# A change to a kernel

A Trainium2 kernel in raw Bass. Each change is traced through the code before it is run; then its result is given, and at the end why.

## The inputs

From the reference program:

~~~python
D_MODEL = 1024
BATCH = 1
SEQ = 512
DEPTH = 2
MIX_WIDTH = D_MODEL
SSM_WIDTH = MIX_WIDTH // 2
POOL_WIDTH = MIX_WIDTH - SSM_WIDTH
SSM_GROUP = 16
SSM_GROUPS = SSM_WIDTH // SSM_GROUP
SSM_STATE = 64
POOL_WINDOWS = (2, 4, 8, 16)
POOL_GROUPS = 4
POOL_GROUP_WIDTH = POOL_WIDTH // POOL_GROUPS
PEER_HEADS = 8
PEER_N_KEYS = 128
PEER_N_EXPERTS = PEER_N_KEYS * PEER_N_KEYS
PEER_KEY_DIM = 256
PEER_HALF = PEER_KEY_DIM // 2
PEER_TOPK = 16
PEER_CHUNK = 128
RMS_EPS = 1e-6
DT_MIN = 1e-3
DT_MAX = 1e-1
kernel_name = 'hybrid_s5_pool_peer'
_drawn_inputs = setup_inputs
def setup_inputs(seed: int = 0) -> dict:
    key = jax.random.key(seed)
    ks = jax.random.split(key, 26)
    f32 = jnp.float32
    def nrm(k, shape, scale):
        return jax.random.normal(k, shape, f32) * scale
    def gain(k, shape):
        return 1.0 + 0.05 * jax.random.normal(k, shape, f32)
    nl, g, p, hh = DEPTH, SSM_GROUPS, SSM_STATE, SSM_GROUP
    x = jax.random.normal(ks[0], (BATCH, SEQ, D_MODEL), f32)
    norm_mix = gain(ks[1], (nl, D_MODEL))
    w_in = nrm(ks[2], (nl, D_MODEL, MIX_WIDTH), D_MODEL ** -0.5)
    a_re = -0.5 + 0.01 * jax.random.normal(ks[3], (nl, g, p), f32)
    a_im = math.pi * jnp.arange(p, dtype=f32) + 0.01 * jax.random.normal(ks[4], (nl, g, p), f32)
    log_dt = jax.random.uniform(ks[5], (nl, g), f32, math.log(DT_MIN), math.log(DT_MAX))
    b_re = nrm(ks[6], (nl, g, p, hh), (2 * hh) ** -0.5)
    b_im = nrm(ks[7], (nl, g, p, hh), (2 * hh) ** -0.5)
    c_re = nrm(ks[8], (nl, g, hh, p), (2 * p) ** -0.5)
    c_im = nrm(ks[9], (nl, g, hh, p), (2 * p) ** -0.5)
    d_skip = nrm(ks[10], (nl, g, hh), 1.0)
    w_glu = nrm(ks[11], (nl, SSM_WIDTH, SSM_WIDTH), SSM_WIDTH ** -0.5)
    b_glu = nrm(ks[12], (nl, SSM_WIDTH), 0.02)
    w_pool = nrm(ks[13], (nl, POOL_GROUPS, POOL_GROUP_WIDTH, POOL_GROUP_WIDTH), POOL_GROUP_WIDTH ** -0.5)
    pool_scale = gain(ks[14], (nl, POOL_WIDTH))
    g_out_ssm = gain(ks[15], (nl, SSM_WIDTH))
    g_out_pool = gain(ks[16], (nl, POOL_WIDTH))
    w_out = nrm(ks[17], (nl, MIX_WIDTH, D_MODEL), MIX_WIDTH ** -0.5)
    norm_ffn = gain(ks[18], (nl, D_MODEL))
    w_q = nrm(ks[19], (nl, D_MODEL, PEER_HEADS * PEER_KEY_DIM), D_MODEL ** -0.5)
    k1 = nrm(ks[20], (nl, PEER_N_KEYS, PEER_HALF), PEER_HALF ** -0.5)
    k2 = nrm(ks[21], (nl, PEER_N_KEYS, PEER_HALF), PEER_HALF ** -0.5)
    u_experts = nrm(ks[22], (nl, PEER_N_EXPERTS, D_MODEL), D_MODEL ** -0.5)
    v_experts = nrm(ks[23], (nl, PEER_N_EXPERTS, D_MODEL), PEER_HEADS ** -0.5)
    norm_final = gain(ks[24], (D_MODEL,))
    return {'x': x, 'norm_mix': norm_mix, 'w_in': w_in, 'a_re': a_re, 'a_im': a_im,
            'log_dt': log_dt, 'b_re': b_re, 'b_im': b_im, 'c_re': c_re, 'c_im': c_im,
            'd_skip': d_skip, 'w_glu': w_glu, 'b_glu': b_glu, 'w_pool': w_pool,
            'pool_scale': pool_scale, 'g_out_ssm': g_out_ssm, 'g_out_pool': g_out_pool,
            'w_out': w_out, 'norm_ffn': norm_ffn, 'w_q': w_q, 'k1': k1, 'k2': k2,
            'u_experts': u_experts, 'v_experts': v_experts, 'norm_final': norm_final}
def setup_inputs(seed=0):
    import zlib
    import numpy as np
    out = dict(_drawn_inputs(seed))
    spreads = {}
    factors = {'a_re': 8.0, 'b_glu': 3.921}
    for name, (base, spread) in spreads.items():
        noise = np.random.default_rng([zlib.crc32(name.encode()), seed]).standard_normal(out[name].shape)
        drawn = base * np.exp(spread * noise) if base else spread * noise
        out[name] = __import__('jax').numpy.asarray(drawn.astype(out[name].dtype))
    for name, factor in factors.items():
        out[name] = (out[name] * factor).astype(out[name].dtype)
    return out
~~~

## The kernel

This version passes the check below. Parts that the changes do not touch are left out, as marked.

~~~python
import math
from contextlib import ExitStack
import concourse.bass as bass
from concourse import mybir
F32 = mybir.dt.float32
I32 = mybir.dt.int32
U32 = mybir.dt.uint32
ALU = mybir.AluOpType
ACT = mybir.ActivationFunctionType
AX_X = mybir.AxisListType.X
P = 128
D = 1024
# ... lines 13 to 16 left out
KD = D // P
SSM = D // 2
CT = SSM // P
GROUP_CH = 16
STATE = 64
BLOCKS = (SSM // GROUP_CH) * STATE // P
BLOCK_CH = 2 * GROUP_CH
HALF = P // 2
WINDOWS = (2, 4, 8, 16)
HALO = 16
# ... lines 27 to 46 left out
LAM_RE, LAM_IM, LOG_DT = 0, BLOCKS, 2 * BLOCKS
G_MIX = 3 * BLOCKS
# ... lines 49 to 53 left out
PARAMS = G_POOL + CT
BC = BLOCKS * GROUP_CH
# ... lines 56 to 58 left out
def slot_plan():
    short = 0
    while (CHOICES - short * (SLOTS - 2)) % SLOTS:
# ... lines 62 to 77 left out
def build(nc, x, win, wout, wglu, wpool, wq, keys, params, bc, gffn, gfinal, uv, x_state, out):
    ctx = ExitStack()
    with ctx:
        def sb(name, shape, dt=F32):
            return ctx.enter_context(nc.sbuf_tensor(name, shape, dt))
        def sem(name):
            return ctx.enter_context(nc.semaphore(name))
# ... lines 85 to 89 left out
        par = sb("par", [P, PARAMS])
# ... lines 91 to 100 left out
        h_next = sb("h_next", [P, D])
        hT = sb("hT", [P, KD, P])
        uT = sb("uT", [P, CT, P])
        poolT = sb("poolT", [P, CT, HALO + P])
        work = sb("work", [P, 3 * D])
        tab_c = sb("tab_c", [P, BLOCKS, HALF])
        tab_s = sb("tab_s", [P, BLOCKS, HALF])
        bT = [sb("bT_re", [P, CT, P]), sb("bT_im", [P, CT, P])]
        cw = [sb("cw_re", [P, BLOCKS, BLOCK_CH]), sb("cw_im", [P, BLOCKS, BLOCK_CH])]
        state = sb("state", [P, 2, BLOCKS])
        small = sb("small", [P, 12, BLOCKS])
# ... lines 112 to 124 left out
        bank = ctx.enter_context(nc.psum_tensor("bank", [P, 4, 512], F32))
# ... lines 126 to 135 left out
        def q_part(head):
            flat = uT[:, :, :].rearrange("p a b -> p (a b)")
            return flat[:, 256 * (head % 2):256 * (head % 2 + 1)]
        final_in = sem("final_in")
        par_in = sem("par_in")
        bc_in = sem("bc_in")
# ... lines 142 to 149 left out
        dve_own = sem("dve_own")
# ... lines 151 to 163 left out
        acc_dve = sem("acc_dve")
        mix_done_sp = sem("mix_done_sp")
        final_sp = sem("final_sp")
        acc_free_pe = sem("acc_free_pe")
        out_sp = sem("out_sp")
        sq_dve = sem("sq_dve")
# ... lines 170 to 176 stand in the diff
        win_used_sp = sem("win_used_sp")
        projA_act = sem("projA_act")
        projB_act = sem("projB_act")
        halo_act = sem("halo_act")
        uT_pe = sem("uT_pe")
        uT_dve = sem("uT_dve")
# ... lines 183 to 206 left out
        score_free_pe = sem("score_free_pe")
        e_act = sem("e_act")
        e_dve = sem("e_dve")
        front_done_sp = sem("front_done_sp")
        xfront_free_sp = sem("xfront_free_sp")
        xpend_free_act = sem("xpend_free_act")
# ... lines 213 to 218 stand in the diff
        @block.sync
        def _(sp):
            def load_win(m, layer):
                sp.dma_start(win_sb[m % WIN_SLOTS], win[layer, m]).then_inc(win_in[m % WIN_SLOTS], 16)
            def loads(f, layer, first, begin=False):
# ... lines 224 to 243 stand in the diff
                    sp.dma_start(wpool_sb[:, :, :], wpool[layer]).then_inc(weights_in, 16)
                    sp.dma_start(keys_sb[:, :, :], keys[layer]).then_inc(weights_in, 16)
                    sp.dma_start(gffn_sb[:, :], gffn[layer]).then_inc(weights_in, 16)
                for m in range(WIN_SLOTS, KD):
                    sp.wait_ge(win_used_sp, 1)
                    sp.sem_inc(win_used_sp, -1)
                    load_win(m, layer)
                if first:
# ... lines 252 to 261 left out
            loads(0, 0, True, begin=True)
# ... lines 263 to 288 left out
        def _(pool):
# ... lines 290 to 298 left out
            def choices(a, b):
                for k in range(a, b):
                    if k % PAIR == 0:
                        pool.wait_ge(idx_pool, 1)
                        pool.sem_inc(idx_pool, -1)
                    if FREED[k]:
                        pool.wait_ge(slot_free_pool, FREED[k])
                        pool.sem_inc(slot_free_pool, -FREED[k])
                    if FREED_DVE[k]:
                        pool.wait_ge(slot_free_by_dve_pool, FREED_DVE[k])
                        pool.sem_inc(slot_free_by_dve_pool, -FREED_DVE[k])
                    nc.gpsimd.indirect_dma_start(
                        out=slots[SLOT_OF[k]][:, :], out_offset=None, in_=uv[:, :],
                        in_offset=bass.IndirectOffsetOnAxis(ap=rows_of[:, k:k + 1], axis=0),
                    ).then_inc(row_in[SLOT_OF[k]], 16)
            def step(more):
                if more:
# ... lines 316 to 353 left out
        def _(act):
            def choices(a, b):
                for k in range(a, b):
                    d = k % DOTS
                    if k % PAIR == 0:
                        act.wait_ge(gates_act, 1)
                        act.sem_inc(gates_act, -1)
                    act.wait_ge(dot_act, 1)
                    act.sem_inc(dot_act, -1)
                    nc.scalar.activation(gelu_sb[:, d:d + 1], dots[:, d:d + 1], ACT.Gelu).then_inc(act_own, 1)
                    act.wait_ge(act_own, 1)
                    act.sem_inc(act_own, -1)
                    nc.scalar.activation(dots[:, d:d + 1], gelu_sb[:, d:d + 1], ACT.Copy, scale=gates[:, k:k + 1]).then_inc(act_own, 1)
                    act.wait_ge(act_own, 1)
                    act.sem_inc(act_own, -1)
                    if k in DVE_SUMS:
                        act.sem_inc(scale_dve, 1)
                        continue
# ... lines 372 to 380 stand in the diff
                act.wait_ge(act_own, 1)
                act.sem_inc(act_own, -1)
                nc.scalar.activation(small[:, 4, :], small[:, 2, :], ACT.Sin, scale=0.5)
                nc.scalar.activation(small[:, 5, :], small[:, 2, :], ACT.Sin).then_inc(set_dve, 1)
            def square_x(f):
                act.wait_ge(x_in, 16 * (f + 1))
                nc.scalar.activation(h_next[:, :], x_front[:, :], ACT.Square, accum_out=stat[:, 2:3]).then_inc(sq_dve, 1)
            def keep_x():
                act.wait_ge(xpend_free_act, 1)
                act.sem_inc(xpend_free_act, -1)
                nc.scalar.activation(x_pend[:, :], x_front[:, :], ACT.Copy).then_inc(act_own, 1)
# ... lines 392 to 401 stand in the diff
            def ssm_input():
                act.wait_ge(projA_act, 1)
                act.sem_inc(projA_act, -1)
                nc.scalar.activation(uT[:, :, :], bank[:, 2, :].rearrange("p (a b) -> p a b", a=CT), ACT.Copy).then_inc(act_own, 1)
                act.wait_ge(act_own, 1)
                act.sem_inc(act_own, -1)
                act.sem_inc(uT_pe, 1)
                act.sem_inc(uT_dve, 1)
            def pool_input():
# ... lines 411 to 414 left out
                nc.scalar.activation(poolT[:, :, HALO:], bank[:, 3, :].rearrange("p (a b) -> p a b", a=CT), ACT.Copy).then_inc(act_own, 1)
# ... lines 416 to 419 left out
            def gelu_y():
                act.wait_ge(y_act, 1)
                act.sem_inc(y_act, -1)
                nc.scalar.activation(uT[:, :, :], uT[:, :, :], ACT.Gelu).then_inc(y1_pe, 1)
            def glu_gate():
                act.wait_ge(glu_act, 1)
                act.sem_inc(glu_act, -1)
                for n in range(CT):
                    last = nc.scalar.activation(piece(n * P, P), ff[:, 1, n * P:(n + 1) * P], ACT.Sigmoid,
                                                bias=par[:, B_GLU + n:B_GLU + n + 1])
                last.then_inc(sg_dve, 1)
            def square_mixed():
                act.wait_ge(xmid_act, 1)
                act.sem_inc(xmid_act, -1)
                nc.scalar.activation(h_next[:, :], x_front[:, :], ACT.Square, accum_out=stat[:, 10:11]).then_inc(sq_dve, 1)
            def h_turned():
                act.wait_ge(hT2_act, 1)
                act.sem_inc(hT2_act, -1)
                nc.scalar.activation(hT[:, :, :].rearrange("p a b -> p (a b)"),
                                     bank[:, 0:2, :].rearrange("p a b -> p (a b)"), ACT.Copy).then_inc(hT2_pe, 1)
            def query(h):
                act.wait_ge(q_act, 1)
                act.sem_inc(q_act, -1)
                nc.scalar.activation(q_part(h), bank[:, 2 + h % 2, 0:256], ACT.Copy).then_inc(qT_pe, 1)
# ... lines 444 to 447 left out
            def step(f, layer_f, first, more):
# ... lines 449 to 453 left out
                choices(4, 9)
                query(5)
                choices(9, 11)
                if more:
                    square_x(f)
                choices(11, 14)
# ... lines 460 to 467 stand in the diff
                exp_scores(3)
                if not more:
# ... lines 470 to 478 stand in the diff
                choices(43, 81)
                gelu_y()
                choices(81, 87)
                glu_gate()
                choices(87, 97)
                square_mixed()
# ... lines 485 to 492 left out
                choices(116, 117)
                exp_scores(0)
                choices(117, 121)
                query(3)
                choices(121, CHOICES)
            act.wait_ge(consts_act, 1)
# ... lines 499 to 506 stand in the diff
            glu_gate()
            square_mixed()
            h_turned()
            query(0)
            query(1)
            exp_scores(0)
# ... lines 513 to 522 left out
        def _(pe):
            def choices(a, b):
                for k in range(a, b):
                    if k == 0:
                        pe.wait_ge(acc_free_pe, 1)
                        pe.sem_inc(acc_free_pe, -1)
                    if k in DVE_SUMS:
                        continue
                    pe.wait_ge(diag_pe, 1)
                    pe.sem_inc(diag_pe, -1)
                    nc.tensor.matmul(acc[:, 0:512], diag[:, DIAG_OF[k], :], slots[SLOT_OF[k]][:, D:D + 512],
                                     start=k == 0, stop=k == CHOICES - 1, skip_group_check=True).then_inc(diag_free_act, 1)
                    nc.tensor.matmul(acc[:, 512:1024], diag[:, DIAG_OF[k], :], slots[SLOT_OF[k]][:, D + 512:2 * D],
                                     start=k == 0, stop=k == CHOICES - 1, skip_group_check=True).then_inc(slot_free_pool, 1)
                if b == CHOICES:
                    pe.drain().then_inc(acc_dve, 1)
            def turn_maps():
                pe.wait_ge(bd_pe, 1)
                pe.sem_inc(bd_pe, -1)
                for ri in range(2):
                    for q in range(CT):
                        last = nc.tensor.transpose(bank[:, ri, q * P:(q + 1) * P],
                                                   h_next[:, ri * 512 + q * P:ri * 512 + (q + 1) * P], ident[:, :])
                last.then_inc(bdT_dve, 1)
            def turn_x():
                pe.wait_ge(xn_pe, 1)
                pe.sem_inc(xn_pe, -1)
                for k in range(KD):
                    last = nc.tensor.transpose(bank[:, k // 4, (k % 4) * P:(k % 4 + 1) * P],
                                               h_next[:, k * P:(k + 1) * P], ident[:, :])
                last.then_inc(hTp_dve, 1)
            def project(f, m):
# ... lines 555 to 558 left out
                pe.wait_ge(win_in[m % WIN_SLOTS], (f * turns + m // WIN_SLOTS + 1) * 16)
                for k in range(KD):
                    last = nc.tensor.matmul(bank[:, 2 + m // CT, (m % CT) * P:(m % CT + 1) * P],
                                            win_sb[m % WIN_SLOTS][:, k, :], hT[:, k, :], start=k == 0, stop=k == KD - 1)
                    if k == 0 and m == CT:
                        last.then_inc(projA_act, 1)
                if m < KD - WIN_SLOTS:
# ... lines 566 to 573 stand in the diff
                    pe.sem_inc(poolT_pe, -1)
                else:
                    pe.wait_ge(bu_free_pe, 1)
                    pe.sem_inc(bu_free_pe, -1)
                for i in range(4):
                    for ri in range(2):
                        last = nc.tensor.matmul(bank[:, i, ri * P:(ri + 1) * P], bT[ri][32 * i:32 * i + 32, q, :],
                                                uT[32 * i:32 * i + 32, q, :], start=True, stop=True)
                last.then_inc(bu_dve, 1)
            def state_outputs(q):
# ... lines 584 to 586 left out
                for i in range(4):
                    for ri in range(2):
                        last = nc.tensor.matmul(ff[32 * i:32 * i + 32, 0, q * P:(q + 1) * P], cw[ri][:, 4 * q + i, :],
                                                work[:, a + ri * 512 + i * P:a + ri * 512 + (i + 1) * P],
                                                start=ri == 0, stop=ri == 1)
# ... lines 592 to 595 left out
            def glu(n):
# ... lines 597 to 599 left out
                for k in range(CT):
                    last = nc.tensor.matmul(ff[:, 1, n * P:(n + 1) * P], wglu_sb[:, k, n * P:(n + 1) * P], uT[:, k, :],
# ... lines 602 to 604 left out
            def mix_pools(layer, first):
                pe.wait_ge(pooled_pe, 1)
                pe.sem_inc(pooled_pe, -1)
                if first:
                    pe.wait_ge(weights_in, 16 * 4 * (layer + 1))
                for g in range(CT):
                    last = nc.tensor.matmul(bank[:, 0, g * P:(g + 1) * P], wpool_sb[:, g, :], hT[:, CT + g, :],
                                            start=True, stop=True)
                last.then_inc(poolmix_dve, 1)
            def project_out(half, n, layer, first):
                if half == 1 and n == 0:
                    pe.wait_ge(mixB_pe, 1)
                    pe.sem_inc(mixB_pe, -1)
                    if first:
                        pe.wait_ge(wout_in, 16 * (layer + 1))
                dst = bank[:, 2 + n, :] if half == 1 else ff[:, n, :]
                for k in range(CT):
                    last = nc.tensor.matmul(dst, hT[:, half * CT + k, :], wout_sb[:, half * CT + k, n * 512:(n + 1) * 512],
# ... lines 623 to 625 left out
            def sums():
                pe.wait_ge(mixA_pe, 1)
                pe.sem_inc(mixA_pe, -1)
                for half, a in ((0, 512), (1, 1536)):
                    for k in range(CT):
                        last = nc.tensor.matmul(bank[:, 1, half:half + 1], work[:, a + k * P:a + (k + 1) * P], ones[:, :],
                                                start=k == 0, stop=k == CT - 1)
                last.then_inc(sums_dve, 1)
            def turn_h():
                pe.wait_ge(h_pe, 1)
                pe.sem_inc(h_pe, -1)
                for k in range(KD):
                    last = nc.tensor.transpose(bank[:, k // 4, (k % 4) * P:(k % 4 + 1) * P],
                                               h_next[:, k * P:(k + 1) * P], ident[:, :])
                last.then_inc(hT2_act, 1)
            def query(h, half):
                for k in range(KD):
                    last = nc.tensor.matmul(bank[:, 2 + h % 2, half * P:(half + 1) * P],
                                            wq_sb[:, k, (2 * h + half) * P:(2 * h + half + 1) * P], hT[:, k, :],
# ... lines 645 to 647 left out
            def scores(h, begin=False):
                pe.wait_ge(qT_pe, 1)
                pe.sem_inc(qT_pe, -1)
                if not begin:
# ... lines 652 to 657 left out
            def step(f, layer_f, first, more):
                at = 0
                for h in range(4, HEADS):
                    c = 5 * (h - 4)
                    choices(at, c)
                    if h > 4:
                        scores(h - 1)
                    query(h, 0)
                    choices(c, c + 2)
# ... lines 667 to 690 stand in the diff
                    state_inputs(q)
                    choices(42 + 8 * q, 47 + 8 * q)
                    state_outputs(q - 1)
                    at = 47 + 8 * q
                choices(at, 77)
                state_outputs(3)
                choices(77, 82)
                mix_pools(layer_f, first)
# ... lines 699 to 702 left out
                project_out(1, 0, layer_f, first)
                choices(87, 89)
                project_out(1, 1, layer_f, first)
                choices(89, 91)
                sums()
                project_out(0, 0, layer_f, first)
                choices(91, 92)
                project_out(0, 1, layer_f, first)
# ... lines 711 to 713 left out
                if first:
                    pe.wait_ge(wq_in, 16 * (layer_f + 1))
# ... lines 716 to 733 left out
                query(3, 0)
                choices(117, 119)
                query(3, 1)
                choices(119, 122)
                scores(3)
                choices(122, CHOICES)
# ... lines 740 to 750 stand in the diff
            state_outputs(3)
            for n in range(CT):
                glu(n)
            mix_pools(0, True)
            project_out(1, 0, 0, True)
            project_out(1, 1, 0, True)
# ... lines 757 to 763 left out
            for h in range(4):
                query(h, 0)
                query(h, 1)
                scores(h, begin=h < 2)
# ... lines 768 to 775 left out
        def _(dve):
# ... lines 777 to 787 left out
            def choices(s, a, b):
                for k in range(a, b):
                    j = SLOT_OF[k]
                    dve.wait_ge(row_in[j], (s * TURNS[j] + TURN[k] + 1) * 16)
                    V.tensor_tensor_reduce(out=slots[j][:, 0:D], in0=slots[j][:, 0:D], in1=h_dot[:, :],
                                           scale=1.0, scalar=0.0, op0=ALU.mult, op1=ALU.add,
                                           accum_out=dots[:, k % DOTS:k % DOTS + 1]).then_inc(dot_act, 1)
                    if k - SUM_LAG in DVE_SUMS:
                        add_row(k - SUM_LAG)
# ... lines 797 to 803 left out
                dve.sem_inc(acc_dve, -1)
                tt(x_pend[:, :], x_pend[:, :], acc[:, :], ALU.add).then_inc(dve_own, 1)
                dve.wait_ge(dve_own, 1)
                dve.sem_inc(dve_own, -1)
                dve.sem_inc(acc_free_pe, 1)
            def handover():
# ... lines 810 to 818 stand in the diff
                tt(lr, lam_re, dt, ALU.mult)
                tt(th, lam_im, dt, ALU.mult).then_inc(dve_own, 1)
                dve.wait_ge(dve_own, 1)
                dve.sem_inc(dve_own, -1)
                V.tensor_scalar(t, th, 1.0 / (2 * math.pi), ROUND, ALU.mult, ALU.add).then_inc(dve_own, 1)
                dve.wait_ge(dve_own, 1)
# ... lines 825 to 827 left out
                dve.sem_inc(dve_own, -1)
                for part in (TWO_PI_1, TWO_PI_2, TWO_PI_3):
                    V.scalar_tensor_tensor(th, t, -part, th, ALU.mult, ALU.add).then_inc(dve_own, 1)
                    dve.wait_ge(dve_own, 1)
                    dve.sem_inc(dve_own, -1)
                V.tensor_scalar(th, th, PI_BELOW, -PI_BELOW, ALU.min, ALU.max).then_inc(dve_own, 1)
# ... lines 834 to 839 stand in the diff
                dve.wait_ge(dve_own, 1)
                dve.sem_inc(dve_own, -1)
                V.tensor_scalar(c1, c1, -2.0, 1.0, ALU.mult, ALU.add).then_inc(dve_own, 1)
                dve.wait_ge(dve_own, 1)
                dve.sem_inc(dve_own, -1)
                tt(ar, r, c1, ALU.mult)
                tt(ai, r, s1, ALU.mult).then_inc(dve_own, 1)
                dve.wait_ge(dve_own, 1)
                dve.sem_inc(dve_own, -1)
                tt(t, lam_re, lam_re, ALU.mult)
                tt(sh, lam_im, lam_im, ALU.mult).then_inc(dve_own, 1)
                dve.wait_ge(dve_own, 1)
                dve.sem_inc(dve_own, -1)
                tt(t, t, sh, ALU.add).then_inc(dve_own, 1)
# ... lines 854 to 856 left out
                V.tensor_scalar(ar, ar, 1.0, None, ALU.subtract).then_inc(dve_own, 1)
                dve.wait_ge(dve_own, 1)
                dve.sem_inc(dve_own, -1)
                tt(zr, ar, lam_re, ALU.mult)
                tt(sh, ai, lam_im, ALU.mult).then_inc(dve_own, 1)
                dve.wait_ge(dve_own, 1)
                dve.sem_inc(dve_own, -1)
                tt(zr, zr, sh, ALU.add).then_inc(dve_own, 1)
                dve.wait_ge(dve_own, 1)
                dve.sem_inc(dve_own, -1)
                tt(zi, ai, lam_re, ALU.mult)
                tt(sh, ar, lam_im, ALU.mult).then_inc(dve_own, 1)
                dve.wait_ge(dve_own, 1)
                dve.sem_inc(dve_own, -1)
                tt(zi, zi, sh, ALU.subtract).then_inc(dve_own, 1)
                dve.wait_ge(dve_own, 1)
                dve.sem_inc(dve_own, -1)
                tt(zr, zr, t, ALU.mult)
# ... lines 875 to 886 stand in the diff
                zib = zi.unsqueeze(2).broadcast_to([P, BLOCKS, GROUP_CH])
                V.memset(h_next[:, :], 0.0)
                V.memset(cw[0][:, :, :], 0.0)
                V.memset(cw[1][:, :, :], 0.0)
                for out_i, (p, q, op) in enumerate(((b_re, b_im, ALU.subtract), (b_im, b_re, ALU.add))):
                    tt(t1, p, zrb, ALU.mult)
# ... lines 893 to 898 left out
                        dve.wait_ge(dve_own, 1)
                        dve.sem_inc(dve_own, -1)
                dve.sem_inc(bd_pe, 1)
                for half in range(2):
                    rows, cols = slice(64 * half, 64 * half + 64), slice(16 * half, 16 * half + 16)
                    V.tensor_copy(cw[0][rows, :, cols], c_re[rows])
# ... lines 905 to 919 stand in the diff
                    tt(m2, tab_s[:, :, 0:n], sn, ALU.mult).then_inc(dve_own, 1)
                    dve.wait_ge(dve_own, 1)
                    dve.sem_inc(dve_own, -1)
                    tt(tab_c[:, :, n:2 * n], m1, m2, ALU.subtract).then_inc(dve_own, 1)
                    dve.wait_ge(dve_own, 1)
                    dve.sem_inc(dve_own, -1)
                    tt(m1, tab_c[:, :, 0:n], sn, ALU.mult)
                    tt(m2, tab_s[:, :, 0:n], cn, ALU.mult).then_inc(dve_own, 1)
                    dve.wait_ge(dve_own, 1)
                    dve.sem_inc(dve_own, -1)
                    tt(tab_s[:, :, n:2 * n], m1, m2, ALU.add).then_inc(dve_own, 1)
# ... lines 931 to 946 stand in the diff
                mean_square(2, 0, 1, D)
            def halo(first):
                if first:
                    V.memset(poolT[:, :, 0:HALO], 0.0).then_inc(dve_own, 1)
                    dve.wait_ge(dve_own, 1)
                    dve.sem_inc(dve_own, -1)
                else:
                    V.tensor_copy(poolT[:, :, 0:HALO], poolT[:, :, P:P + HALO]).then_inc(dve_own, 1)
                    dve.wait_ge(dve_own, 1)
                    dve.sem_inc(dve_own, -1)
                dve.sem_inc(halo_act, 1)
            def turned_x():
                dve.wait_ge(hTp_dve, 1)
                dve.sem_inc(hTp_dve, -1)
                gain = par[:, G_MIX:G_MIX + KD].unsqueeze(2).broadcast_to([P, KD, P])
                tt(hT[:, :, :], bank[:, 0:2, :].rearrange("p a (b c) -> p (a b) c", c=P), gain, ALU.mult).then_inc(hT_pe, 1)
            def tabs(q):
                return [t[:, 4 * q:4 * q + 4, :].unsqueeze(2).broadcast_to([P, 4, 2, HALF]) for t in (tab_c, tab_s)]
            def spaces(q):
                a = (q % 2) * D
                return piece(a, 4, 2, HALF), piece(2048, 4, 2, HALF), piece(a + 512, 4, 2, HALF), piece(2560, 4, 2, HALF)
            def scan(q, half):
                re, re_out, im, im_out = spaces(q)
                for i in range(4):
                    b = 4 * q + i
                    decay = small[:, 3, b:b + 1].broadcast_to([P, HALF])
                    V.tensor_tensor_scan(re_out[:, i, half, :], decay, re[:, i, half, :], state[:, 0, b:b + 1],
                                         ALU.mult, ALU.add)
                    last = V.tensor_tensor_scan(im_out[:, i, half, :], decay, im[:, i, half, :], state[:, 1, b:b + 1],
# ... lines 976 to 979 left out
            def turn_back(q):
# ... lines 981 to 988 left out
                A, B, C, E = spaces(q)
                tc, ts = tabs(q)
                re = bank[:, :, 0:P].rearrange("p i (h t) -> p i h t", h=2)
                im = bank[:, :, P:2 * P].rearrange("p i (h t) -> p i h t", h=2)
# ... lines 993 to 1000 left out
            def first_half(q):
                A, B, C, E = spaces(q)
# ... lines 1003 to 1007 left out
                c64, s64 = (t[:, 4 * q:4 * q + 4, HALF - 1] for t in (tab_c, tab_s))
                zr, zi = B[:, :, 0, HALF - 1], E[:, :, 0, HALF - 1]
                for n, (u, v) in enumerate(((zr, c64), (zi, s64), (zr, s64), (zi, c64))):
# ... lines 1011 to 1014 left out
                tt(state[:, 0, 4 * q:4 * q + 4], hand[:, 0, :], hand[:, 1, :], ALU.subtract)
                tt(state[:, 1, 4 * q:4 * q + 4], hand[:, 2, :], hand[:, 3, :], ALU.add).then_inc(dve_own, 1)
                dve.wait_ge(dve_own, 1)
                dve.sem_inc(dve_own, -1)
            def second_half(q):
                scan(q, 1)
                A, B, C, E = spaces(q)
# ... lines 1022 to 1026 left out
            def turn_forth(q):
                A, B, C, E = spaces(q)
# ... lines 1029 to 1038 left out
                V.tensor_copy(state[:, 0, 4 * q:4 * q + 4], A[:, :, 1, HALF - 1])
                V.tensor_copy(state[:, 1, 4 * q:4 * q + 4], C[:, :, 1, HALF - 1]).then_inc(dve_own, 1)
                dve.wait_ge(dve_own, 1)
                dve.sem_inc(dve_own, -1)
            def skip():
                tt(uT[:, :, :], uT[:, :, :], par[:, D_SKIP:D_SKIP + CT].unsqueeze(2).broadcast_to([P, CT, P]), ALU.mult).then_inc(dve_own, 1)
                dve.wait_ge(dve_own, 1)
                dve.sem_inc(dve_own, -1)
            def ssm_output():
                dve.wait_ge(y_dve, 1)
                dve.sem_inc(y_dve, -1)
                tt(uT[:, :, :], uT[:, :, :], ff[:, 0, :].rearrange("p (a b) -> p a b", a=CT), ALU.add).then_inc(y_act, 1)
            L = HALO + P
            sums = [poolT[:, :, :], piece(1024, CT, L), piece(1600, CT - 1, L), piece(2032, CT - 2, L), piece(2320, 1, L)]
# ... lines 1053 to 1061 left out
            def pooled(first):
                for n, w in enumerate(WINDOWS):
                    V.scalar_tensor_tensor(hT[:, CT + n, :], sums[n + 1][:, 0, HALO:], 1.0 / w, poolT[:, n, HALO:],
# ... lines 1065 to 1067 left out
                    if first:
# ... lines 1069 to 1071 left out
                        tt(hT[:, CT + n, 0:HALO], sums[n + 1][:, 0, HALO:2 * HALO], poolT[:, n, HALO:2 * HALO], ALU.subtract).then_inc(dve_own, 1)
# ... lines 1073 to 1075 left out
            def pool_output():
# ... lines 1077 to 1079 left out
                tt(yp, bank[:, 0, :].rearrange("p (a b) -> p a b", a=CT),
                   par[:, P_SCALE:P_SCALE + CT].unsqueeze(2).broadcast_to([P, CT, P]), ALU.mult).then_inc(dve_own, 1)
# ... lines 1082 to 1084 left out
                tt(hT[:, CT:2 * CT, :], yp, par[:, G_POOL:G_POOL + CT].unsqueeze(2).broadcast_to([P, CT, P]),
                   ALU.mult).then_inc(mixB_pe, 1)
            def gated():
                dve.wait_ge(sg_dve, 1)
                dve.sem_inc(sg_dve, -1)
                tt(uT[:, :, :], uT[:, :, :], piece(0, CT, P), ALU.mult).then_inc(dve_own, 1)
                dve.wait_ge(dve_own, 1)
                dve.sem_inc(dve_own, -1)
                tt(piece(512, CT, P), uT[:, :, :], uT[:, :, :], ALU.mult)
                tt(hT[:, 0:CT, :], uT[:, :, :], par[:, G_SSM:G_SSM + CT].unsqueeze(2).broadcast_to([P, CT, P]),
                   ALU.mult).then_inc(mixA_pe, 1)
            def head_squares():
                dve.wait_ge(sums_dve, 1)
                dve.sem_inc(sums_dve, -1)
                V.tensor_scalar(stat[:, 4:6], bank[:, 1, 0:2], 1.0 / SSM, EPS, ALU.mult, ALU.add).then_inc(dve_own, 1)
# ... lines 1100 to 1102 left out
            def residual():
# ... lines 1104 to 1111 left out
                V.scalar_tensor_tensor(x_front[:, :], bank[:, 2:4, :].rearrange("p a b -> p (a b)"), stat[:, 7:8],
# ... lines 1113 to 1117 left out
            def square_mixed(layer, first):
                if first:
# ... lines 1120 to 1123 left out
            def normed_mixed():
                dve.wait_ge(rstd_dve, 1)
                dve.sem_inc(rstd_dve, -1)
                V.scalar_tensor_tensor(h_next[:, :], x_front[:, :], stat[:, 9:10], gffn_sb[:, :], ALU.mult, ALU.mult).then_inc(dve_own, 1)
# ... lines 1128 to 1150 left out
            def top_pairs(h):
# ... lines 1152 to 1155 left out
                tt(piece(CAND, TOPK, TOPK), v16[:, 0, :].unsqueeze(2).broadcast_to([P, TOPK, TOPK]),
                   v16[:, 1, :].unsqueeze(1).broadcast_to([P, TOPK, TOPK]), ALU.add).then_inc(dve_own, 1)
# ... lines 1158 to 1172 left out
            def lookup(n, side):
# ... lines 1174 to 1188 left out
                tt(hot, digit_f.unsqueeze(2).broadcast_to([P, PAIR, TOPK]),
                   iota16[:, :].unsqueeze(1).broadcast_to([P, PAIR, TOPK]), ALU.is_equal).then_inc(dve_own, 1)
# ... lines 1191 to 1193 left out
                tt(hot4, hot4, ids.unsqueeze(2).broadcast_to([P, 2, TOPK, TOPK]), ALU.mult).then_inc(dve_own, 1)
# ... lines 1195 to 1216 left out
            def share_gates(n):
# ... lines 1218 to 1226 left out
                tt(g3, g3, hsum[:, :].unsqueeze(2).broadcast_to([P, 2, TOPK]), ALU.mult).then_inc(dve_own, 1)
# ... lines 1228 to 1247 left out
            def step(s, layer_s, f, layer_f, first, more):
# ... lines 1249 to 1260 left out
                if more:
# ... lines 1262 to 1267 left out
                top_keys(6)
                choices(s, 17, 18)
                second_ids(2, layer_s)
                share_gates(2)
                choices(s, 18, 19)
                top_pairs(6)
# ... lines 1274 to 1280 stand in the diff
                first_ids(3)
                choices(s, 25, 26)
                second_ids(3, layer_s)
                dve.sem_inc(front_done_sp, 1)
                choices(s, 26, 27)
                share_gates(3)
                if not more:
                    choices(s, 27, 60)
                    finished_tiles()
                    choices(s, 60, 66)
                    scale_finished()
# ... lines 1292 to 1303 stand in the diff
                    choices(s, c, c + 2)
                    first_half(q)
                    choices(s, c + 2, c + 4)
                    second_half(q)
                    choices(s, c + 4, c + 6)
                    turn_forth(q)
# ... lines 1310 to 1317 left out
                pooled(first)
# ... lines 1319 to 1327 left out
                square_mixed(layer_f, first)
# ... lines 1329 to 1341 left out
                second_ids(0, layer_f)
# ... lines 1343 to 1353 left out
            dve.sem_inc(consts_dve, -1)
            for n, w in enumerate(WINDOWS):
                V.tensor_scalar(invcnt[:, n, :], iota16[:, :], 1.0, float(w), ALU.add, ALU.min).then_inc(dve_own, 1)
                dve.wait_ge(dve_own, 1)
                dve.sem_inc(dve_own, -1)
            V.reciprocal(invcnt[:, :, :], invcnt[:, :, :]).then_inc(dve_own, 1)
# ... lines 1360 to 1368 stand in the diff
                second_half(q)
                turn_forth(q)
            skip()
            ssm_output()
            windows()
            pooled(True)
# ... lines 1375 to 1415 left out
def kernel(x, norm_mix, w_in, a_re, a_im, log_dt, b_re, b_im, c_re, c_im, d_skip, w_glu, b_glu, w_pool,
# ... lines 1417 to 1428 left out
    def states(a):
        return a.reshape(DEPTH, BLOCKS, P).transpose(0, 2, 1)
    def channels(a, k):
        return a.reshape(DEPTH, k, P).transpose(0, 2, 1)
    def maps(a):
        return a.reshape(DEPTH, BLOCKS, P, GROUP_CH).transpose(0, 2, 1, 3).reshape(DEPTH, P, BC)
    arrays = {
# ... lines 1436 to 1442 left out
        "params": np.concatenate([
# ... lines 1444 to 1446 left out
        "bc": np.concatenate([maps(b_re), maps(b_im), maps(c_re.transpose(0, 1, 3, 2)),
                              maps(c_im.transpose(0, 1, 3, 2))], axis=2),
# ... lines 1449 to 1463 left out
~~~

## The check

Each version is built for the chip and then run in the instruction-level simulator with its race detector on. The run must end, and the outputs must be finite and agree with the reference within bounds. A version can fail by a data race, a semaphore race, a deadlock, NaN or inf, wrong values, a read of memory that it has not written, or a refusal by the build. The simulator fills memory that was never written with NaN and refuses most reads of bytes that still belong to an earlier tile.

## Change 1, to the kernel above

~~~diff
--- before.py
+++ after.py
@@ -170,7 +170,6 @@
         ms_pool = sem("ms_pool")
         rstd_dve = sem("rstd_dve")
         rstd_act = sem("rstd_act")
-        maps_act = sem("maps_act")
         xn_pe = sem("xn_pe")
         hTp_dve = sem("hTp_dve")
         hT_pe = sem("hT_pe")
@@ -213,6 +212,7 @@
         set_act = sem("set_act")
         set_dve = sem("set_dve")
         bd_pe = sem("bd_pe")
+        maps_pe = sem("maps_pe")
         bdT_dve = sem("bdT_dve")
         block = ctx.enter_context(nc.Block())
         final = [wq_sb[:, i, 0:D] for i in range(5)]
@@ -224,20 +224,20 @@
                 if not begin:
                     sp.wait_ge(mix_done_sp, 1)
                     sp.sem_inc(mix_done_sp, -1)
-                load_win(0, layer)
-                load_win(1, layer)
-                if not begin:
                     sp.wait_ge(xfront_free_sp, 1)
                     sp.sem_inc(xfront_free_sp, -1)
                 src = x_state if layer else x
                 row = (f - layer * TILES) * P
                 sp.dma_start(x_front[:, :], src[bass.ds(row, P), :]).then_inc(x_in, 16)
+                if first:
+                    sp.dma_start(par[:, :], params[layer]).then_inc(par_in, 16)
+                load_win(0, layer)
+                load_win(1, layer)
+                if first:
+                    sp.dma_start(tab_c[:, :, :].rearrange("p a b -> p (a b)"), bc[layer]).then_inc(bc_in, 16)
                 if not begin:
                     sp.wait_ge(front_done_sp, 1)
                     sp.sem_inc(front_done_sp, -1)
-                if first:
-                    sp.dma_start(par[:, :], params[layer]).then_inc(par_in, 16)
-                    sp.dma_start(hT[:, :, :].rearrange("p a b -> p (a b)"), bc[layer]).then_inc(bc_in, 16)
                 load_win(2, layer)
                 if first:
                     sp.dma_start(wglu_sb[:, :, :], wglu[layer]).then_inc(weights_in, 16)
@@ -372,9 +372,10 @@
                     act.wait_ge(diag_free_act, 1)
                     act.sem_inc(diag_free_act, -1)
                     nc.scalar.activation(diag[:, DIAG_OF[k], :], ident[:, :], ACT.Copy, scale=dots[:, d:d + 1]).then_inc(diag_pe, 1)
-            def setup(layer):
+            def step_sizes(layer):
                 act.wait_ge(par_in, 16 * (layer + 1))
                 nc.scalar.activation(small[:, 0, :], par[:, LOG_DT:LOG_DT + BLOCKS], ACT.Exp).then_inc(set_dve, 1)
+            def sines():
                 act.wait_ge(set_act, 1)
                 act.sem_inc(set_act, -1)
                 nc.scalar.activation(small[:, 3, :], small[:, 1, :], ACT.Exp).then_inc(act_own, 1)
@@ -392,10 +393,7 @@
                 act.wait_ge(act_own, 1)
                 act.sem_inc(act_own, -1)
                 act.sem_inc(xfront_free_sp, 1)
-            def normed(first):
-                if first:
-                    act.wait_ge(maps_act, 1)
-                    act.sem_inc(maps_act, -1)
+            def normed():
                 act.wait_ge(rstd_act, 1)
                 act.sem_inc(rstd_act, -1)
                 nc.scalar.activation(h_next[:, :], x_front[:, :], ACT.Copy, scale=stat[:, 1:2]).then_inc(xn_pe, 1)
@@ -460,8 +458,8 @@
                 query(6)
                 choices(14, 16)
                 exp_scores(2)
-                if more and not first:
-                    normed(False)
+                if more:
+                    normed()
                 choices(16, 19)
                 query(7)
                 choices(19, 26)
@@ -470,9 +468,13 @@
                     choices(26, CHOICES)
                     return
                 if first:
-                    setup(layer_f)
-                    normed(True)
-                choices(26, 36)
+                    choices(26, 27)
+                    step_sizes(layer_f)
+                    choices(27, 30)
+                    sines()
+                    choices(30, 36)
+                else:
+                    choices(26, 36)
                 ssm_input()
                 choices(36, 43)
                 pool_input()
@@ -499,8 +501,9 @@
             act.sem_inc(consts_act, -1)
             act.sem_inc(diag_free_act, DIAGS - 1)
             square_x(0)
-            setup(0)
-            normed(True)
+            step_sizes(0)
+            normed()
+            sines()
             ssm_input()
             pool_input()
             gelu_y()
@@ -566,8 +569,11 @@
                     last.then_inc(win_used_sp, 1)
                 if m == KD - 1:
                     last.then_inc(projB_act, 1)
-            def state_inputs(q):
+            def state_inputs(q, first=False):
                 if q == 0:
+                    if first:
+                        pe.wait_ge(maps_pe, 1)
+                        pe.sem_inc(maps_pe, -1)
                     pe.wait_ge(uT_pe, 1)
                     pe.sem_inc(uT_pe, -1)
                     pe.wait_ge(poolT_pe, 1)
@@ -667,24 +673,22 @@
                     query(h, 1)
                     at = c + 2
                 choices(at, 18)
-                if more and not first:
+                if more:
                     turn_x()
                 choices(18, 20)
                 scores(HEADS - 1)
                 if not more:
                     choices(20, CHOICES)
                     return
-                choices(20, 24)
-                if first:
-                    turn_maps()
-                    turn_x()
-                at = 24
+                at = 20
                 for m, c in enumerate((24, 26, 31, 33, 35, 38, 40, 42)):
                     choices(at, c)
                     project(f, m)
                     at = c
+                    if first and m == 3:
+                        turn_maps()
                 choices(at, 44)
-                state_inputs(0)
+                state_inputs(0, first)
                 at = 44
                 for q in range(1, 4):
                     choices(at, 42 + 8 * q)
@@ -740,11 +744,12 @@
             pe.wait_ge(consts_pe, 1)
             pe.sem_inc(consts_pe, -1)
             pe.sem_inc(acc_free_pe, 1)
-            turn_maps()
             turn_x()
             for m in range(KD):
                 project(0, m)
-            state_inputs(0)
+                if m == 3:
+                    turn_maps()
+            state_inputs(0, True)
             for q in range(1, 4):
                 state_inputs(q)
                 state_outputs(q - 1)
@@ -810,9 +815,9 @@
                 V.tensor_copy(h_dot[:, :], h_next[:, :]).then_inc(dve_own, 1)
                 dve.wait_ge(dve_own, 1)
                 dve.sem_inc(dve_own, -1)
-            def setup(layer):
-                dt, lr, th, r, sh, s1, c1, ar, ai, zr, zi, t = (small[:, i, :] for i in range(12))
-                lam_re, lam_im = par[:, LAM_RE:LAM_RE + BLOCKS], par[:, LAM_IM:LAM_IM + BLOCKS]
+            dt, lr, th, r, sh, s1, c1, ar, ai, zr, zi, t = (small[:, i, :] for i in range(12))
+            lam_re, lam_im = par[:, LAM_RE:LAM_RE + BLOCKS], par[:, LAM_IM:LAM_IM + BLOCKS]
+            def angles(layer):
                 dve.wait_ge(set_dve, 1)
                 dve.sem_inc(set_dve, -1)
                 dve.wait_ge(par_in, 16 * (layer + 1))
@@ -834,6 +839,7 @@
                 dve.wait_ge(dve_own, 1)
                 dve.sem_inc(dve_own, -1)
                 dve.sem_inc(set_act, 1)
+            def input_scales():
                 dve.wait_ge(set_dve, 1)
                 dve.sem_inc(set_dve, -1)
                 tt(c1, sh, sh, ALU.mult).then_inc(dve_own, 1)
@@ -875,12 +881,13 @@
                 tt(zi, zi, t, ALU.mult).then_inc(dve_own, 1)
                 dve.wait_ge(dve_own, 1)
                 dve.sem_inc(dve_own, -1)
+            def maps(layer):
                 dve.wait_ge(bc_in, 16 * (layer + 1))
-                raw = hT[:, :, :].rearrange("p a b -> p (a b)")
+                raw = tab_c[:, :, :].rearrange("p a b -> p (a b)")
                 b_re, b_im, c_re, c_im = (raw[:, i * BC:(i + 1) * BC].rearrange("p (b h) -> p b h", h=GROUP_CH)
                                           for i in range(4))
                 bd = [h_next[:, i * 512:(i + 1) * 512].rearrange("p (b c) -> p b c", c=BLOCK_CH) for i in range(2)]
-                flat = uT[:, :, :].rearrange("p a b -> p (a b)")
+                flat = poolT[:, :, :].rearrange("p a b -> p (a b)")
                 t1 = flat[:, 0:BC].rearrange("p (b h) -> p b h", h=GROUP_CH)
                 t2 = flat[:, BC:2 * BC].rearrange("p (b h) -> p b h", h=GROUP_CH)
                 zrb = zr.unsqueeze(2).broadcast_to([P, BLOCKS, GROUP_CH])
@@ -905,15 +912,25 @@
                     V.tensor_scalar(cw[1][rows, :, cols], c_im[rows], -1.0, None, ALU.mult).then_inc(dve_own, 1)
                     dve.wait_ge(dve_own, 1)
                     dve.sem_inc(dve_own, -1)
-                V.tensor_copy(tab_c[:, :, 0:1], c1.unsqueeze(2))
-                V.tensor_copy(tab_s[:, :, 0:1], s1.unsqueeze(2)).then_inc(dve_own, 1)
-                dve.wait_ge(dve_own, 1)
-                dve.sem_inc(dve_own, -1)
-                pool_space = poolT[:, :, :].rearrange("p a b -> p (a b)")
-                n = 1
-                while n < HALF:
-                    m1 = flat[:, 0:BLOCKS * n].rearrange("p (b n) -> p b n", n=n)
-                    m2 = pool_space[:, 0:BLOCKS * n].rearrange("p (b n) -> p b n", n=n)
+            def keep_maps():
+                dve.wait_ge(bdT_dve, 1)
+                dve.sem_inc(bdT_dve, -1)
+                for ri in range(2):
+                    V.tensor_copy(bT[ri][:, :, :].rearrange("p a b -> p (a b)"), bank[:, ri, :])
+                V.memset(state[:, :, :], 0.0).then_inc(dve_own, 1)
+                dve.wait_ge(dve_own, 1)
+                dve.sem_inc(dve_own, -1)
+                dve.sem_inc(maps_pe, 1)
+            def tables(first_n, last_n):
+                if first_n == 1:
+                    V.tensor_copy(tab_c[:, :, 0:1], c1.unsqueeze(2))
+                    V.tensor_copy(tab_s[:, :, 0:1], s1.unsqueeze(2)).then_inc(dve_own, 1)
+                    dve.wait_ge(dve_own, 1)
+                    dve.sem_inc(dve_own, -1)
+                n = first_n
+                while n < last_n:
+                    m1 = h_next[:, 0:BLOCKS * n].rearrange("p (b n) -> p b n", n=n)
+                    m2 = h_next[:, 512:512 + BLOCKS * n].rearrange("p (b n) -> p b n", n=n)
                     cn = tab_c[:, :, n - 1:n].broadcast_to([P, BLOCKS, n])
                     sn = tab_s[:, :, n - 1:n].broadcast_to([P, BLOCKS, n])
                     tt(m1, tab_c[:, :, 0:n], cn, ALU.mult)
@@ -931,16 +948,6 @@
                     dve.wait_ge(dve_own, 1)
                     dve.sem_inc(dve_own, -1)
                     n *= 2
-                dve.wait_ge(bdT_dve, 1)
-                dve.sem_inc(bdT_dve, -1)
-                for ri in range(2):
-                    V.tensor_copy(bT[ri][:, :, :].rearrange("p a b -> p (a b)"), bank[:, ri, :]).then_inc(dve_own, 1)
-                    dve.wait_ge(dve_own, 1)
-                    dve.sem_inc(dve_own, -1)
-                dve.sem_inc(maps_act, 1)
-                V.memset(state[:, :, :], 0.0).then_inc(dve_own, 1)
-                dve.wait_ge(dve_own, 1)
-                dve.sem_inc(dve_own, -1)
             def square_x():
                 dve.wait_ge(sq_dve, 1)
                 dve.sem_inc(sq_dve, -1)
@@ -1274,7 +1281,7 @@
                 choices(s, 19, 22)
                 top_keys(7)
                 choices(s, 22, 23)
-                if more and not first:
+                if more:
                     turned_x()
                 top_pairs(7)
                 choices(s, 23, 25)
@@ -1292,12 +1299,25 @@
                     choices(s, 66, CHOICES)
                     return
                 if first:
-                    setup(layer_f)
+                    choices(s, 27, 28)
+                    angles(layer_f)
+                    choices(s, 28, 31)
+                    input_scales()
+                    choices(s, 31, 32)
+                    maps(layer_f)
                     halo(True)
-                    turned_x()
+                    choices(s, 32, 37)
+                    keep_maps()
+                    choices(s, 37, 38)
+                    tables(1, 8)
+                    choices(s, 38, 40)
+                    tables(8, 32)
+                    choices(s, 40, 42)
+                    tables(32, HALF)
+                    choices(s, 42, 46)
                 else:
                     halo(False)
-                choices(s, 27, 46)
+                    choices(s, 27, 46)
                 for q in range(4):
                     c = 46 + 8 * q
                     turn_back(q)
@@ -1360,9 +1380,13 @@
             dve.wait_ge(dve_own, 1)
             dve.sem_inc(dve_own, -1)
             square_x()
-            setup(0)
+            angles(0)
+            turned_x()
+            input_scales()
+            maps(0)
             halo(True)
-            turned_x()
+            keep_maps()
+            tables(1, HALF)
             for q in range(4):
                 turn_back(q)
                 first_half(q)
~~~

### Trace

1. The diff, hunk by hunk.
 - Semaphores: `maps_act` goes, `maps_pe` comes.
 - SP `loads`: all loads now follow `xfront_free_sp`. x and `par` go first, then win 0 and 1, then bc into `tab_c` (was `hT`). `front_done_sp` now gates only win 2 and later loads.
 - ACT: `setup` splits into `step_sizes` and `sines`; `normed` loses its `maps_act` wait and runs at choice 16 also when `first`.
 - PE: `state_inputs(0, first)` waits on `maps_pe`; `turn_x` moves to 18 for every tile; `turn_maps` moves after `project(f, 3)`.
 - DVE: `setup` splits into `angles`, `input_scales`, `maps`, `keep_maps` and `tables`. Raw maps are in `tab_c`, products in `poolT`, table scratch in `h_next`. `turned_x` moves to choice 23 also when `first`.
 - Prologues follow the same pattern, with `turned_x` after `angles(0)`.

2. Shapes. BLOCKS = 32*64/128 = 16 and BC = 256, so bc has 1024 columns and `tab_c` has 16*64 = 1024. t1 and t2 take 512 of `poolT`'s 4*144 = 576 columns. In `tables`, the last trip has n = 32, so m1 is `h_next` 0:512 and m2 is 512:1024. All are in bounds.

3. Can the bc DMA overwrite `tab_c` while the previous layer's last tile reads it? The tables are built only when `first`, so every tile of a layer needs them intact. The last reader is `turn_forth(3)`. The later DVE `residual` leads to `xmid_act`. ACT's `keep_x` copies that final `x_front` and then increments `xfront_free_sp`, on which SP waits before the DMA. The old `par` readers fall under the same chain, among them G_SSM through `mixA_pe`, G_POOL through `mixB_pe`, and B_GLU through `sg_dve`, all ahead of the residual. Overwriting old data is ordered.

4. `h_next` in `maps`. ACT writes it in `normed`, PE reads it in `turn_x`, and DVE waits on `hTp_dve` in `turned_x`, which stands before `maps` in both the step and the prologue. `V.memset(h_next...)` is safe. `tables` reuses `h_next` only after `keep_maps` has waited on `bdT_dve`, the increment of the last transpose; the skill's TensorE page states that matmuls complete in program order. ACT's next write, `square_mixed`, waits on `xmid_act`. Ordered.

5. Banks 0 and 1. `turn_x` writes them and `turned_x` reads them; its `hT_pe` increment is what makes `hT` available to `project`, although the wait lines at 555 to 558 are left out. `turn_maps` follows project 3. It also waits on `bd_pe`, which DVE increments after `turned_x` in program order with intervening `dve_own` waits, so that closes without the omitted lines. Meanwhile projects 4 to 7 write bank 3, which is disjoint from the banks `keep_maps` reads. `state_inputs(0, first)` writes banks 0 to 3 after `wait_ge(maps_pe, 1)`. The two bT copies have no increment of their own, but the memset after them does; VectorE is a strict FIFO whose next op does not start until the pipe is empty, so the memset's completion follows theirs. Closed.

6. `poolT` and `uT`. `halo(True)` follows `maps` on DVE and increments `halo_act`; the waits in `pool_input` are left out, though that semaphore is meant for ACT. `maps` no longer touches `uT`, so `ssm_input` needs no ordering against it. No fault is visible there.

7. Deadlock in step(first). DVE reaches `angles` after choice 27, needing ACT `step_sizes` after 26. ACT reaches `sines` after 29, needing dots 28 and 29. DVE supplies these right after `angles` and then waits in `input_scales` after 30. PE waits on `bd_pe` after choice 32; DVE gives it after choice 31. DVE waits on `bdT_dve` after 36, and ACT can serve 32 because `sines` is already behind it. PE waits on `maps_pe` at 44; DVE gives it at 37. No cycle is found. `set_dve` holds one increment at a time, since `sines` waits on `set_act`.
 In the prologue, ACT runs step_sizes, normed, sines; DVE runs square_x, angles, turned_x, input_scales. `sines` needs only `angles`, and `turned_x` needs only `normed` and `turn_x`. No cycle.

8. `hT`. `turned_x` at 23 writes it after PE `turn_x` completes, and `turn_x` follows query(7) in PE order. The bc DMA no longer targets `hT`. Ordered.

9. New earlier reads of `par`. `turned_x` has `gain = par[:, G_MIX:G_MIX + KD]`, columns 48 to 55, multiplied into `hT`. Who writes those bytes for layer 1, and does DVE wait? The writer is `sp.dma_start(par[:, :], params[layer]).then_inc(par_in, 16)`. The DVE wait is `dve.wait_ge(par_in, 16 * (layer + 1))` in `angles`.
 - Prologue: `angles(0)` precedes `turned_x()`, so the wait for 16 covers the read.
 - Step with first, layer 1: the DVE order is choices 19 to 21, `top_keys(7)`, choice 22, `turned_x()`, `top_pairs(7)`, choices up to 26, choice 27, then `angles(layer_f)`. The wait for 32 comes after the read.
 - Before the change, `setup(layer_f)` held that wait and `turned_x()` followed it.

10. Could another chain carry `par_in` to DVE by then? `turned_x` itself waits only on `hTp_dve`. PE `turn_x` waits on `xn_pe`. ACT `normed` waits on `rstd_act` and earlier on `x_in` in `square_x(f)`. ACT's own `par_in` wait is in `step_sizes`, after choice 26, while `normed` is at 16. `x_in` belongs to a different DMA, issued before the `par` DMA, so its completion says nothing of `par`. The skill's DMA page adds that even DMAs on one queue are unordered apart from their completion semaphores. SP's wait for `front_done_sp` no longer stands before the `par` load, and it never gave DVE a completion. Lines 1249 to 1260 and 1262 to 1267 are left out; the diff leaves them unchanged, and the printed passing code needed no `par_in` wait there.

11. Consequence. In layer 1's first tile, the DMA write of `par` and the DVE read of columns 48 to 55 have no ordering. The DMA may well land early in time, leaving the values right, but its completion is never waited for before the read. If late, layer 0's gains would be used.

12. Weighing. Shapes, banks, `h_next`, `tab_c` and the handshakes close on printed lines. The open fault is the layer-1 `turned_x` read of `par` ahead of its `par_in` wait, present on every schedule. The race detector should report it before any value comparison. The forecast is a data race; the remaining doubt is an unseen wait in the omitted DVE lines.

Verdict before the run: it fails with a data race (chance of passing: 8 in 100).

### Result

The version failed with a data race.

~~~text
RaceCondition: Single-core race (core 0)
READ(par) without proper synchronization with prior op WRITE(par) that updates par_in to 32, but this READ only waited on par_in >= 16. The prior op is SDMA packets on HWDGE queue of SP (qSPDynamicHW) engines 0,1,2,3,4,5,6,7,8,9,10,11,12,13,14,15 (#48 on engine 0).
Prior Instruction I-138 :  SP DMACopy out=[dt.float32@par_set:[[76, 128], [1, 76]]] in=[dt.float32@params_dram_set+9728:[[76, 128], [1, 76]]] queue=qSPDynamicHW mode=Copy oob_is_err=True cce_op=AluOpType.bypass single_packet=False ant_dge_precooked=True  update:S[par_in]+=16
Current Instruction I-15038 : DVE TensorTensor out=[dt.float32@hT_set:[[1024, 128], [1, 1024]]] in=[dt.float32@bank_set:[[2048, 128], [1, 1024]], dt.float32@par_set+48:[[76, 128], [1, 8], [0, 128]]] op=AluOpType.mult  update:S[hT_pe]++1
~~~

## Trying a fix

Steps 9 to 11 found this: I-138 is the layer-1 `par` load raising `par_in` to 32; I-15038 is the multiply in `turned_x`, whose `+48` is G_MIX, ordered only by layer 0's wait for 16. DVE needs the count 32 before that call.

~~~diff
--- before.py
+++ after.py
@@ -1283,4 +1283,6 @@
                 choices(s, 22, 23)
                 if more:
+                    if first:
+                        dve.wait_ge(par_in, 16 * (layer_f + 1))
                     turned_x()
                 top_pairs(7)
~~~

The added wait asks for 32 on DVE before columns 48 to 55 are read, and the prologue already waits in `angles(0)`. It closes no cycle: SP issues the load right after x, on which `turn_x` already depends, and before any wait on `front_done_sp`. No bytes or counts change. What weighs against it is a fault hidden later in layer 1's first tile, though layer 0 uses the same handshakes in its prologue. Chance of passing: 85 in 100.

The patched version passed the check.

The pass confirms that the count of 32 was the missing order; the patched version was not run on a chip. It cures the fault and keeps `turned_x()` at choice 23, `normed()` at 16 and the new load order. What it gives up is that DVE stops there until `par` has landed. No other printed call of `turned_x()` needs mending: in the prologue `angles(0)` waits before `turned_x()`.

## Why change 1 failed

The message names the missing wait, and the DMA page of the Trainium skill gives the rule: only the full completion count says that a transfer has landed, so the count of the earlier x load says nothing of `par`. In the starting kernel `setup(layer_f)` waited for that count before `turned_x()`, and `if more and not first` barred the early call. A chip is exposed too: a late load would scale layer 1's first tile with layer 0's or mixed gains.

The trace in hindsight. The forecast before the first run was right. Step 9 decided it, and step 10 closed the detour through `x_in`. Step 10 says too much with "unordered apart from their completion semaphores": within one ring a later packet's write does come after an earlier packet's read. That order does not say when `par` has landed, so the step's conclusion holds. Step 5 is false in "whose next op does not start until the pipe is empty": the VectorE page of the Trainium skill says that a next op that is not held starts earlier, and that DRAIN is no data-visibility fence. The two bT copies carry no increment of their own; what covers them is the strict FIFO, not an empty pipe. The patched version leaves those lines as they are and passes, so the check accepts them. Step 12 is false in that the handshakes "close on printed lines": the `xmid_act` increment and the call of `keep_x` in step 3, the `hT_pe` wait of step 5 and the `pool_input` waits of step 6 are left out. The pass settles these doubts for the simulator. The unseen DVE lines of step 10 are settled by the failure message, which gives the count that the read had waited for.

To carry over. When a helper is moved ahead of a sibling that held the wait for a DMA, list every operand the helper reads and, for each load that rewrites one, find a wait for that load's new full count, or for that of a later load on the same queue that runs on all the same SDMA engines, ordered before the read, either on the reading engine or on another engine that then signals it. The first use after a reload is the place to look; here it is the first tile of layer 1.
